# A change to a kernel

A Trainium2 kernel in Tile for eight cores. Each change is traced through the code before it is run; then its result is given, and at the end why.

## The inputs

From the reference program:

~~~python
D_MODEL = 1024
BATCH = 1
SEQ = 256
DEPTH = 2
CHUNK = 64
Q_BLOCK = 128
N_A_LAYERS = DEPTH // 2
N_B_LAYERS = DEPTH - N_A_LAYERS
DIFF_HEAD_DIM = 64
DIFF_V_DIM = 2 * DIFF_HEAD_DIM
DIFF_HEADS = D_MODEL // DIFF_V_DIM
DIFF_WIDTH = DIFF_HEADS * DIFF_V_DIM
MLA_NOPE_DIM = 128
MLA_ROPE_DIM = 64
MLA_V_DIM = 128
MLA_HEADS = D_MODEL // MLA_V_DIM
MLA_Q_RANK = 384
MLA_KV_RANK = 256
ROPE_BASE = 10000.0
N_EXPERTS = 32
N_GROUPS = 8
TOP_K = 2
EXPERT_FF = 256
NORM_EPS = 1e-5
DEEPNORM_ALPHA = (2 * DEPTH) ** 0.25
DEEPNORM_BETA = (8 * DEPTH) ** -0.25
kernel_name = 'hybrid_diffattn_mla_moe_deepnorm'
_drawn_inputs = setup_float32
def setup_float32(seed: int = 0) -> dict:
    key = jax.random.key(0)
    ks = jax.random.split(key, 19)
    d = D_MODEL
    def nrm(k, shape, scale):
        return jax.random.normal(k, shape, dtype=jnp.float32) * scale
    return {
        'x': nrm(ks[0], (BATCH, SEQ, d), 1.0),
        'diff_w_qkv': nrm(ks[1], (N_A_LAYERS, d, 3 * DIFF_WIDTH), d ** -0.5),
        'diff_lambda': nrm(ks[2], (N_A_LAYERS, 4, DIFF_HEAD_DIM), 0.1),
        'diff_subln_g': 1.0 + nrm(ks[3], (N_A_LAYERS, DIFF_V_DIM), 0.01),
        'diff_w_o': nrm(ks[4], (N_A_LAYERS, DIFF_WIDTH, d), DEEPNORM_BETA * DIFF_WIDTH ** -0.5),
        'mla_w_kv_a': nrm(ks[5], (d, MLA_KV_RANK + MLA_ROPE_DIM), d ** -0.5),
        'mla_kv_norm_g': 1.0 + nrm(ks[6], (MLA_KV_RANK,), 0.01),
        'mla_w_kv_b': nrm(ks[7], (MLA_KV_RANK, MLA_HEADS * (MLA_NOPE_DIM + MLA_V_DIM)), MLA_KV_RANK ** -0.5),
        'mla_w_q_a': nrm(ks[8], (N_B_LAYERS, d, MLA_Q_RANK), d ** -0.5),
        'mla_q_norm_g': 1.0 + nrm(ks[9], (N_B_LAYERS, MLA_Q_RANK), 0.01),
        'mla_w_q_b': nrm(ks[10], (N_B_LAYERS, MLA_Q_RANK, MLA_HEADS * (MLA_NOPE_DIM + MLA_ROPE_DIM)), MLA_Q_RANK ** -0.5),
        'mla_w_o': nrm(ks[11], (N_B_LAYERS, MLA_HEADS * MLA_V_DIM, d), DEEPNORM_BETA * (MLA_HEADS * MLA_V_DIM) ** -0.5),
        'router_w': nrm(ks[12], (d, N_EXPERTS), d ** -0.5),
        'router_b': nrm(ks[13], (N_EXPERTS,), 0.01),
        'moe_w_gate': nrm(ks[14], (DEPTH, N_EXPERTS, d, EXPERT_FF), d ** -0.5),
        'moe_w_up': nrm(ks[15], (DEPTH, N_EXPERTS, d, EXPERT_FF), d ** -0.5),
        'moe_w_down': nrm(ks[16], (DEPTH, N_EXPERTS, EXPERT_FF, d), DEEPNORM_BETA * EXPERT_FF ** -0.5),
        'ln_g': 1.0 + nrm(ks[17], (DEPTH, 2, d), 0.01),
        'ln_b': nrm(ks[18], (DEPTH, 2, d), 0.01),
    }
def setup_float32(seed=0):
    import zlib
    import numpy as np
    out = dict(_drawn_inputs(seed))
    spreads = {}
    factors = {'diff_subln_g': 8.0, 'mla_kv_norm_g': 8.0, 'mla_q_norm_g': 8.0}
    for name, (base, spread) in spreads.items():
        noise = np.random.default_rng([zlib.crc32(name.encode()), seed]).standard_normal(out[name].shape)
        drawn = base * np.exp(spread * noise) if base else spread * noise
        out[name] = jnp.asarray(drawn.astype(out[name].dtype))
    for name, factor in factors.items():
        out[name] = (out[name] * factor).astype(out[name].dtype)
    return out
def setup_inputs():
    return {k: jnp.asarray(v).astype(jnp.bfloat16) for k, v in setup_float32(0).items()}
~~~

## The kernel

This version passes the check below. Parts that the changes do not touch are left out, as marked.

~~~python
import math
import numpy as np
import ml_dtypes
import concourse.bass as bass
from concourse import mybir
F32 = mybir.dt.float32
BF = mybir.dt.bfloat16
F16 = mybir.dt.float16
U32 = mybir.dt.uint32
ACT = mybir.ActivationFunctionType
ALU = mybir.AluOpType
AX = mybir.AxisListType
EPS = 1e-5
ALPHA = 4.0 ** 0.25
LAM0 = 0.8 - 0.6 * math.exp(0.0)
QSCALE = 192.0 ** -0.5
GROUPS = [list(range(8))]
CAP = 64
MB = 4
def input_shard_spec():
    c = ("core_a", "core_b", "hbm")
    return {
        "mla_w_kv_b": (None, c),
        "mla_w_q_b": (None, None, c),
        "moe_w_gate": (None, c, None, None),
        "moe_w_up": (None, c, None, None),
        "moe_w_down": (None, c, None, None),
    }
def _bias_table():
    q = np.arange(128)
    out = np.zeros((9, 128, 384), np.float32)
# ... lines 32 to 40 left out
    return out.astype(ml_dtypes.bfloat16)
def _rope_np():
    inv = 10000.0 ** (-np.arange(0, 64, 2, dtype=np.float64) / 64)
    ang = np.arange(256, dtype=np.float64)[None, :] * inv[:, None]
    c, s = np.cos(ang), np.sin(ang)
    return np.concatenate([c, c, -s, s], axis=0).astype(np.float32)
def kernel(tc, ins, outs):
# ... lines 48 to 61 left out
    ):
        def psB(shape=(128, 512), dtype=F32):
            return pp.tile(list(shape), dtype, name="psb", tag="B", bufs=7)
        def after(a, b, sync=True):
            kind = mybir.DependencyClass.Sync if sync else mybir.DependencyClass.NoSync
            why = mybir.DependencyReason.DATA if sync else mybir.DependencyReason.SCHED_ONLY
            tc.add_manual_dep(a.ins, b.ins.name, mybir.DependencyInfo(kind, why))
        def warm(n, dep, src=None):
            src = on512[:] if src is None else src
            w = pp.tile([128, 512], F32, name="warm", tag="W", bufs=1)
            f = src.shape[-1]
            for i in range(n):
                m = nc.tensor.matmul(w[:, 0:f], onesh[:], src, start=True, stop=True, skip_group_check=True)
                if i == 0 and dep is not None:
                    after(m, dep, dep.ins.engine != m.ins.engine)
        chain = []
        stream = []
        def issue(n=None, gate=None, window=4):
            for a in [stream.pop(0) for _ in range(len(stream) if n is None else n)]:
                d = nc.sync.dma_start(out=a[0], in_=a[1])
                if gate is not None:
                    after(d, gate)
                if len(a) == 2:
                    if len(chain) >= window:
                        after(d, chain[-window])
                    chain.append(d)
        onesh = wp.tile([128, 128], F16, name="onesh")
        nc.vector.memset(onesh[:], 1.0)
        onesb = wp.tile([128, 128], BF, name="onesb")
        nc.vector.memset(onesb[:], 1.0)
        ones1 = wp.tile([128, 128], F32, name="ones1")
        nc.vector.memset(ones1[:], 1.0)
        def eye(t, ones):
            nc.gpsimd.affine_select(
                out=t[:], in_=ones[:], pattern=[[1, 128]], compare_op=ALU.is_equal, fill=0.0, base=0, channel_multiplier=-1
            )
        idb = wp.tile([128, 128], BF, name="idb")
        eye(idb, onesb)
        xs = ap.tile([128, 2, 1024], BF, name="xs")
# ... lines 101 to 103 left out
        wqkv = [wp.tile([128, 8, 128], BF, name=f"wqkv{j}") for j in range(3)]
        wsrc = ins["diff_w_qkv"][0].rearrange("(k p) f -> p k f", p=128)
        def load_qkv(j, c):
            nc.sync.dma_start(out=wqkv[j][:, c], in_=wsrc[:, c, bass.ds(pid_sp * 128 + j * 1024, 128)])
        load_qkv(0, slice(0, 8))
        load_qkv(1, slice(0, 4))
        load_qkv(1, slice(4, 8))
        bias0 = wp.tile([128, 384], BF, name="bias0")
        nc.sync.dma_start(out=bias0[:], in_=biasd[bass.ds(pid_sp, 1)].rearrange("o p f -> p (o f)"))
        lamt = wp.tile([128, 2, 2, 64], BF, name="lamt")
# ... lines 114 to 118 left out
        prow = wp.tile([96, 128], BF, name="prow")
        nc.vector.memset(prow[:], 0.0)
        lnr = wp.tile([32, 256], BF, name="lnr")
        wo = wp.tile([128, 8, 1024], BF, name="wo0", tag="wo")
        wosrc = ins["diff_w_o"][0].rearrange("(h p) d -> p h d", p=128)
        rwb = wp.tile([128, 8, 32], BF, name="rwb")
        rb = wp.tile([32, 32], BF, name="rb")
        xq = ap.tile([128, 256], BF, name="xq")
        wqa = wp.tile([128, 8, 384], BF, name="wqa")
        wkva = wp.tile([128, 8, 320], BF, name="wkva")
        csh = wp.tile([128, 32], F32, name="csh")
        c2 = wp.tile([128, 384], F32, name="c2")
        bias1 = wp.tile([128, 384], BF, name="bias1")
        wqb = wp.tile([128, 3, 192], BF, name="wqb")
        wkvb = wp.tile([128, 2, 256], BF, name="wkvb")
        moes = []
        def moe_stream(l):
            ws = [
                (
                    wp.tile([128, 8, 256], BF, name=f"wg{l}{e}", tag="wg", bufs=MB),
                    wp.tile([128, 8, 256], BF, name=f"wu{l}{e}", tag="wu", bufs=MB),
                    wp.tile([128, 2, 1024], BF, name=f"wd{l}{e}", tag="wd", bufs=MB),
                )
                for e in range(4)
            ]
            for e in range(4):
                for i, n in enumerate(("moe_w_gate", "moe_w_up")):
                    src = ins[n][l, e].rearrange("(c p) f -> p c f", p=128)
                    for j in (slice(0, 4), slice(4, 8)):
                        stream.append((ws[e][i][:, j], src[:, j]))
            for e in range(4):
                src = ins["moe_w_down"][l, e].rearrange("(j p) d -> p j d", p=128)
                for j in range(2):
                    stream.append((ws[e][2][:, j], src[:, j]))
            moes.append(ws)
        small = [
            (prow[64:65, :], ins["diff_subln_g"][:, :]),
            (prow[0:32, :], ins["ln_g"].rearrange("l i (c p) -> (l i c) p", p=128)),
            (prow[32:64, :], ins["ln_b"].rearrange("l i (c p) -> (l i c) p", p=128)),
            (prow[65:68, :], ins["mla_q_norm_g"][0].rearrange("(c p) -> c p", p=128)),
            (prow[68:70, :], ins["mla_kv_norm_g"].rearrange("(c p) -> c p", p=128)),
# ... lines 160 to 163 left out
        ]
        small += [(xq[32 * q : 32 * q + 32, :], ins["x"][0][bass.ds(pid_sp * 32, 32), q * 256 : q * 256 + 256]) for q in range(4)]
        for h in range(8):
            stream.append((wo[:, h], wosrc[:, h]))
            stream += [a + (0,) for a in small[2 * h : 2 * h + 2]]
        n_wo = len(stream)
        moe_stream(0)
        for w, n in ((wqa, ins["mla_w_q_a"][0]), (wkva, ins["mla_w_kv_a"])):
            src = n.rearrange("(c p) f -> p c f", p=128)
            for j in (slice(0, 4), slice(4, 8)):
                stream.append((w[:, j], src[:, j]))
        stream += [
            (csh[:], cshd[bass.ds(pid_sp, 1)].rearrange("o p f -> p (o f)")),
            (wkvb[:], ins["mla_w_kv_b"].rearrange("(c p) f -> p c f", p=128)),
# ... lines 178 to 182 left out
        idf = wp.tile([128, 128], F32, name="idf")
        eye(idf, ones1)
        idh = wp.tile([128, 128], F16, name="idh")
        nc.gpsimd.tensor_copy(out=idh[:], in_=idb[:])
        esh = wp.tile([128, 2, 32], F16, name="esh")
        nc.vector.memset(esh[:], 0.0)
        blkf = wp.tile([128, 128], F32, name="blkf")
        pick = wp.tile([32, 8, 4, 32], BF, name="pick")
        pm1 = wp.tile([128, 2], F32, name="pm1")
        nc.vector.memset(pm1[:, 0:1], 1.0)
        nc.vector.memset(pm1[:, 1:2], -1.0)
        eps3 = wp.tile([128, 3], F32, name="eps3")
# ... lines 195 to 197 left out
        mhalf = wp.tile([128, 1], F32, name="mhalf")
        nc.vector.memset(mhalf[:], -0.5)
        nc.scalar.preload_act_table_set("exp_and_others")
        iota2 = wp.tile([128, 2 * CAP], F32, name="iota2")
        nc.gpsimd.iota(iota2[:], [[0, 2], [1, CAP]], base=0, channel_multiplier=0, allow_small_or_imprecise_dtypes=True)
        tri = wp.tile([128, 128], F16, name="tri")
# ... lines 204 to 206 left out
        nc.gpsimd.memset(pick[:], 1.0)
        nc.gpsimd.affine_select(
            out=pick[:], in_=pick[:], pattern=[[-4, 8], [-1, 4], [0, 32]], compare_op=ALU.is_equal, fill=0.0, base=0, channel_multiplier=1
        )
        on512 = wp.tile([128, 512], F16, name="on512")
        nc.gpsimd.memset(on512[:], 1.0)
        warm(24, None, onesh[:])
        i32 = wp.tile([32, 4, 32], BF, name="i32")
        nc.vector.tensor_copy(out=i32[:], in_=idb[0:32, 0:32].unsqueeze(1).to_broadcast([32, 4, 32]))
        i16 = wp.tile([16, 8, 16], BF, name="i16")
        nc.vector.tensor_copy(out=i16[:], in_=idb[0:16, 0:16].unsqueeze(1).to_broadcast([16, 8, 16]))
        bps = psB((128, 144))
        i32f = i32[:].rearrange("k q t -> k (q t)")
        i16f = i16[:].rearrange("k q t -> k (q t)")
        nc.tensor.matmul(bps[:, 0:128], i32f, i32f, start=True, stop=True)
        nc.tensor.matmul(bps[:, 128:144], i16f, i16[:, 0, :], start=True, stop=True)
        nc.scalar.mul(out=blkf[:], in_=bps[:, 0:128], mul=1.0 / 1024)
        for h in range(2):
            nc.scalar.copy(out=esh[:, h, 16 * h : 16 * h + 16], in_=bps[:, 128:144])
        xT = ap.tile([128, 8, 256], BF, name="xT")
# ... lines 227 to 234 left out
        S = [psB((128, 256)) for _ in range(4)]
        KR = [(0, 128), (128, 384)]
        qps = psB((128, 256))
        kps = psB((128, 256))
        for j, ps in ((0, qps), (1, kps)):
            for c in range(8):
                nc.tensor.matmul(ps[:], wqkv[j][:, c, :], xT[:, c, :], start=(c == 0), stop=(c == 7))
        for t, (a, b) in enumerate(KR):
            for cp in range(2):
                nc.tensor.matmul(S[2 * t + cp][:, 0 : b - a], idb[:], bias0[:, a:b], start=True, stop=False, skip_group_check=True)
        qT = ap.tile([128, 256], F32, name="qT")
        kT = ap.tile([128, 256], F32, name="kT")
        nc.scalar.mul(out=qT[:], in_=qps[:], mul=0.125)
        nc.vector.tensor_copy(out=kT[:], in_=kps[:])
        for t, (a, b) in enumerate(KR):
            for cp in range(2):
                r = slice(cp * 64, cp * 64 + 64)
                nc.tensor.matmul(
                    S[2 * t + cp][:, 0 : b - a], qT[r, t * 128 : (t + 1) * 128], kT[r, 0 : b - a], start=False, stop=True, skip_group_check=True
                )
        vp = psB((128, 2, 128))
# ... lines 256 to 260 left out
        v0 = ap.tile([128, 2, 128], F32, name="v0")
        def bct(a, n=8):
            return a.unsqueeze(1).to_broadcast([128, n, 32])
        def bcc(a, n=8):
            return a.unsqueeze(2).to_broadcast([128, n, 32])
        def exchange(dst, src, **kw):
            with tc.collective(replica_groups=GROUPS, shared_outs=[dst], sems=1) as cc:
                (recv,) = cc.sems
                inc = cc.remote_dma_broadcast_einops(dst, src, remote_sem=recv, **kw)
                cc.wait_inc(recv, inc, acquire=[dst])
        ln_sq, ln_mm = [], []
        def ln_stats(st):
            mv = psB((128, 3))
            ln_mm[:] = [nc.tensor.matmul(mv[:], blkf[:], st[:], start=True, stop=True)]
            mvs = kp.tile([128, 3], F32, name="mvs")
            nc.vector.tensor_tensor(out=mvs[:], in0=mv[:], in1=eps3[:], op=ALU.add)
            var = kp.tile([128, 1], F32, name="var")
            nc.vector.scalar_tensor_tensor(
                out=var[:], in0=mvs[:, 0:1], scalar=mvs[:, 1:2], in1=mvs[:, 2:3], op0=ALU.mult, op1=ALU.add
            )
            rstd = kp.tile([128, 1], F32, name="rstd")
            nc.gpsimd.tensor_tensor(out=rstd[:], in0=var[:], in1=mhalf[:], op=ALU.pow)
            return mvs, rstd
        def ln_z(x, ps, alpha_in1=None):
            st = kp.tile([128, 3], F32, name="st")
            z = kp.tile([128, 256], F32, name="z")
            nc.vector.scalar_tensor_tensor(
                out=z[:], in0=x[:], scalar=ALPHA, in1=ps[:], op0=ALU.mult, op1=ALU.add, accum_out=st[:, 0:1]
            )
            nc.gpsimd.tensor_scalar(out=st[:, 1:2], in0=st[:, 0:1], scalar1=-1.0, scalar2=None, op0=ALU.mult)
            junk = kp.tile([128, 256], F32, name="junk")
            ln_sq[:] = [nc.scalar.activation(out=junk[:], in_=z[:], func=ACT.Square, accum_out=st[:, 2:3])]
            return z, st
        def ln_attn(x, ps, l, x1, x1h):
            z, st = ln_z(x, ps)
            zTp = psB((128, 8, 32))
            for j in range(2):
                nc.tensor.transpose(zTp[:, 4 * j : 4 * j + 4, :].rearrange("p q t -> p (q t)"), z[:, j * 128 : (j + 1) * 128], idf[:])
            zT = kp.tile([128, 8, 32], F32, name="zT")
            nc.vector.tensor_copy(out=zT[:], in_=zTp[:])
            mvs, rstd = ln_stats(st)
            L = psB((32, 32))
            for i in range(8):
                nc.tensor.matmul(L[:], zT[:, i, :], grw[l][:, 2 * (i % 4) + i // 4, :], start=(i == 0), stop=(i == 7))
            zg = kp.tile([128, 256], F32, name="zg")
            nc.vector.scalar_tensor_tensor(
                out=zg[:], in0=z[:], scalar=mvs[:, 1:2], in1=gbt[:, 0, 2 * l], op0=ALU.add, op1=ALU.mult
            )
            lg1 = kp.tile([32, 32], F32, name="lg1")
            nc.vector.scalar_tensor_tensor(
                out=lg1[:], in0=grow[l][:], scalar=mvs[0:32, 1:2], in1=L[:], op0=ALU.mult, op1=ALU.add
            )
            lg2 = kp.tile([32, 32], F32, name="lg2")
            nc.vector.scalar_tensor_tensor(
                out=lg2[:], in0=lg1[:], scalar=rstd[0:32, 0:1], in1=brow[l][:], op0=ALU.mult, op1=ALU.add
            )
            x1h_i = nc.vector.scalar_tensor_tensor(
                out=x1h[:], in0=zg[:], scalar=rstd[:, 0:1], in1=gbt[:, 1, 2 * l], op0=ALU.mult, op1=ALU.add
            )
            zs = kp.tile([128, 256], F32, name="zs")
            nc.gpsimd.tensor_scalar(out=zs[:], in0=zg[:], scalar1=rstd[:, 0:1], scalar2=None, op0=ALU.mult)
            nc.gpsimd.tensor_tensor(out=x1[:], in0=zs[:], in1=gbt[:, 1, 2 * l], op=ALU.add)
            ln_sq.append(x1h_i)
            return lg2
        def ln_moe(x1, f, l, dst):
            z, st = ln_z(x1, f)
            mvs, rstd = ln_stats(st)
            zg = kp.tile([128, 256], F32, name="zg")
            nc.vector.scalar_tensor_tensor(
                out=zg[:], in0=z[:], scalar=mvs[:, 1:2], in1=gbt[:, 0, 2 * l + 1], op0=ALU.add, op1=ALU.mult
            )
            nc.vector.scalar_tensor_tensor(
                out=dst[:], in0=zg[:], scalar=rstd[:, 0:1], in1=gbt[:, 1, 2 * l + 1], op0=ALU.mult, op1=ALU.add
            )
        def out_proj(zq, w, lhs):
            first = None
            for n, (h, o) in enumerate(lhs):
                for q in range(4):
                    m = nc.tensor.matmul(
                        zq[32 * q : 32 * q + 32, :], o, w[:, h, q * 256 : q * 256 + 256],
                        start=(n == 0), stop=(n == len(lhs) - 1), skip_group_check=True,
                    )
                    first = first or m
            return first
        def moe(l, lgt, x1h, weights):
            xg = kp.tile([128, 8, 256], F16, name="xg")
            rr = kp.tile([128, 2, 8], F16, name="rr")
            rs = kp.tile([32, 8, 8], F16, name="rs")
            th = kp.tile([32, 8, 4], F32, name="rth")
            nc.scalar.activation(out=th[:].rearrange("p g e -> p (g e)"), in_=lgt[:], func=ACT.Tanh, scale=0.5)
            sel = kp.tile([32, 8, 4], F32, name="sel")
            nc.vector.scalar_tensor_tensor(out=sel[:], in0=th[:], scalar=0.5, in1=rbh[:], op0=ALU.mult, op1=ALU.add)
            hi = kp.tile([32, 8, 2], F32, name="rhi")
            pr = kp.tile([32, 8, 2], F32, name="rpr")
            lo = kp.tile([32, 8, 2], F32, name="rlo")
# ... lines 356 to 358 left out
            t1 = kp.tile([32, 8], F32, name="t1")
            nc.vector.tensor_tensor(out=t1[:], in0=hi[:, :, 0], in1=hi[:, :, 1], op=ALU.add)
            t2 = kp.tile([32, 8], F32, name="t2")
            nc.vector.tensor_tensor(out=t2[:], in0=pr[:, :, 0], in1=pr[:, :, 1], op=ALU.max)
            t3 = kp.tile([32, 8], F32, name="t3")
            nc.vector.tensor_tensor(out=t3[:], in0=hi[:, :, 0], in1=hi[:, :, 1], op=ALU.min)
            t4 = kp.tile([32, 8], F32, name="t4")
            nc.vector.tensor_tensor(out=t4[:], in0=lo[:, :, 0], in1=lo[:, :, 1], op=ALU.max)
            gs = kp.tile([32, 8], F32, name="gs")
            nc.vector.tensor_tensor(out=gs[:], in0=t1[:], in1=t2[:], op=ALU.max)
            sec = kp.tile([32, 8], F32, name="sec")
            nc.vector.tensor_tensor(out=sec[:], in0=t3[:], in1=t4[:], op=ALU.max)
            gm = kp.tile([32, 1], F32, name="gm")
            nc.vector.tensor_reduce(out=gm[:], in_=gs[:], axis=AX.X, op=ALU.max)
            sig = kp.tile([32, 8, 4], F32, name="sig")
            nc.vector.tensor_scalar(out=sig[:], in0=th[:], scalar1=0.5, scalar2=0.5, op0=ALU.mult, op1=ALU.add)
            pk = kp.tile([32, 8, 4], F32, name="pk")
            nc.vector.tensor_tensor(
                out=pk[:], in0=sel[:], in1=sec[:].unsqueeze(2).to_broadcast([32, 8, 4]), op=ALU.is_ge
            )
            ws = kp.tile([32, 8, 4], F32, name="ws")
            nc.vector.tensor_tensor(out=ws[:], in0=pk[:], in1=sig[:], op=ALU.mult)
            cu = kp.tile([32, 8, 4], F32, name="cu")
            ssum = kp.tile([32, 1], F32, name="ssum")
            nc.vector.scalar_tensor_tensor(
                out=cu[:],
                in0=gs[:].unsqueeze(2).to_broadcast([32, 8, 4]),
                scalar=gm[:, 0:1],
                in1=ws[:],
                op0=ALU.is_ge,
                op1=ALU.mult,
                accum_out=ssum[:],
            )
            nc.vector.tensor_scalar(out=rs[:, :, 4], in0=gs[:], scalar1=gm[:, 0:1], scalar2=None, op0=ALU.is_ge)
            rinv = kp.tile([32, 1], F32, name="rinv")
            nc.vector.reciprocal(out=rinv[:], in_=ssum[:])
            nc.gpsimd.memset(rs[:, :, 5:8], 0.0)
            g_rs = nc.vector.tensor_scalar(
                out=rs[:, :, 0:4], in0=cu[:], scalar1=rinv[:, 0:1], scalar2=0.5, op0=ALU.mult, op1=ALU.mult
            )
            with tc.collective(replica_groups=GROUPS, shared_outs=[xg[:], rr[:]], sems=2) as cc:
                sx, sr = cc.sems
                ix = cc.remote_dma_broadcast_einops(xg[:], x1h[:], remote_sem=sx, repeat="R (g t) f -> S (R t) g f", sizes={"g": 8})
                ir = cc.remote_dma_broadcast_einops(rr[:], rs[:], remote_sem=sr, rearrange="R (h t) S f -> S (R t) h f", sizes={"h": 2})
                cc.wait_inc(sr, ir, acquire=[rr[:]])
                cc.wait_inc(sx, ix, acquire=[xg[:]])
            warm(8, ln_sq[1])
            pos = psB((128, 4))
            g_rr = nc.tensor.matmul(pos[:, 0:2], tri[:], rr[:, :, 4], start=True, stop=False, skip_group_check=True)
            nc.tensor.matmul(pos[:, 1:2], onesh[:], rr[:, 0, 4:5], start=False, stop=True, skip_group_check=True)
            nc.tensor.matmul(pos[:, 2:3], onesh[:], rr[:, 0, 4:5], start=True, stop=False, skip_group_check=True)
            nc.tensor.matmul(pos[:, 2:3], onesh[:], rr[:, 1, 4:5], start=False, stop=True, skip_group_check=True)
            off = kp.tile([128, 2], F32, name="off")
            nc.vector.tensor_scalar(out=off[:], in0=rr[:, :, 4], scalar1=-1024.0, scalar2=1024.0, op0=ALU.mult, op1=ALU.add)
            ps_ = kp.tile([128, 2], F32, name="ps_")
            nc.vector.tensor_tensor(out=ps_[:], in0=off[:], in1=pos[:, 0:2], op=ALU.add)
            cnt = kp.tile([1, 1], mybir.dt.int32, name="cnt")
            fs = kp.tile([128, 2, 2, 512], F16, name="fs")
            def one_pass(k):
                if k:
                    nc.vector.tensor_scalar(out=ps_[:], in0=ps_[:], scalar1=float(-CAP), scalar2=None, op0=ALU.add)
                pm = kp.tile([128, 2, 2 * CAP], F16, name="pm")
                for h in range(2):
                    nc.vector.tensor_scalar(out=pm[:, h], in0=iota2[:], scalar1=ps_[:, h : h + 1], scalar2=None, op0=ALU.is_equal)
                xc = kp.tile([128, 8, CAP], F16, name="xc")
                for half in range(2):
# ... lines 425 to 439 left out
                hs = kp.tile([128, 4, 2, CAP], F16, name="hs")
                for e in range(4):
# ... lines 442 to 450 left out
                    tt = kp.tile([128, 2, CAP], F32, name="tt", bufs=2)
                    nc.scalar.activation(out=tt[:], in_=gp[:], func=ACT.Tanh, scale=0.5)
                    if e == 0:
# ... lines 454 to 463 left out
                        wbs = kp.tile([128, 4, CAP], F32, name="wbs")
# ... lines 465 to 468 left out
                        pt = kp.tile([128, 2, 128], F16, name="pt")
                        nc.scalar.copy(out=pt[:], in_=pmt[:])
                    sl = kp.tile([128, 2, CAP], F32, name="sl", bufs=2)
                    nc.vector.scalar_tensor_tensor(
                        out=sl[:], in0=tt[:], scalar=1.0, in1=gp[:], op0=ALU.add, op1=ALU.mult
                    )
                    sw = kp.tile([128, 2, CAP], F32, name="sw", bufs=2)
                    nc.vector.tensor_tensor(
                        out=sw[:], in0=sl[:], in1=wbs[:, e].unsqueeze(1).to_broadcast([128, 2, CAP]), op=ALU.mult
                    )
                    hs0 = nc.vector.tensor_tensor(out=hs[:, e], in0=sw[:], in1=up[:], op=ALU.mult)
                    if e == 0 and k == 0:
                        after(nc.vector.tensor_copy(out=cnt[:], in_=pos[0:1, 2:3]), hs0, False)
                ys = kp.tile([128, 512], F16, name="ys")
                yps = [psB((128, 256)) for _ in range(2)]
                for es_ in ((0,), (1,), (2,), (3,)):
                    for a in range(2):
                        for e in es_:
                            for j in range(2):
                                for n in range(2):
                                    nc.tensor.matmul(
                                        yps[a][n * CAP : (n + 1) * CAP, :],
                                        hs[:, e, j],
                                        weights[e][2][:, j, n * 512 + a * 256 : n * 512 + a * 256 + 256],
                                        start=(e == 0 and j == 0),
                                        stop=(e == 3 and j == 1),
                                        skip_group_check=True,
                                    )
                nc.vector.tensor_copy(out=ys[:, 0:256], in_=yps[0][:])
                nc.scalar.copy(out=ys[:, 256:512], in_=yps[1][:])
                for a in range(2):
                    fp = [psB((128, 2, 256)) for _ in range(2)]
                    for h in range(2):
                        for n in range(2):
                            nc.tensor.matmul(
                                fp[n][:, h],
                                pt[n * CAP : (n + 1) * CAP, h, :],
                                ys[n * CAP : (n + 1) * CAP, a * 256 : a * 256 + 256],
                                start=True,
                                stop=True,
                            )
                    for n in range(2):
                        dst = fs[:, :, n, a * 256 : a * 256 + 256]
                        if k:
                            nc.vector.tensor_tensor(out=dst, in0=dst, in1=fp[n][:], op=ALU.add)
                        elif n == 0:
                            nc.vector.tensor_copy(out=dst, in_=fp[n][:])
                        else:
                            last_fs.append(nc.scalar.copy(out=dst, in_=fp[n][:]))
            last_fs = []
            one_pass(0)
            nreg = nc.values_load(cnt[0:1, 0:1], min_val=0, max_val=256)
            with tc.If(nreg > CAP):
                with tc.For_i(1, 256 // CAP, 1):
                    one_pass(1)
            fr = kp.tile([128, 2, 1024], F16, name="fr")
            exchange(fr[:], fs[:].rearrange("p h n f -> p h (n f)"), rearrange="R (S t) h f -> S (R t) h f")
            fsum = psB((128, 256))
            for h in range(2):
                for q in range(4):
                    nc.tensor.matmul(
                        fsum[32 * q : 32 * q + 32, :], esh[:, h], fr[:, h, q * 256 : q * 256 + 256], start=(h == 0), stop=(h == 1), skip_group_check=True
                    )
            return fsum
        lprod = ap.tile([128, 2, 64], F32, name="lprod")
        nc.gpsimd.tensor_tensor(out=lprod[:], in0=lamt[:, :, 0, :], in1=lamt[:, :, 1, :], op=ALU.mult)
        lsum = ap.tile([128, 2], F32, name="lsum")
        nc.vector.tensor_reduce(out=lsum[:], in_=lprod[:], axis=AX.X, op=ALU.add)
        lexp = ap.tile([128, 2], F32, name="lexp")
        nc.scalar.activation(out=lexp[:], in_=lsum[:], func=ACT.Exp)
        neglam = ap.tile([128, 1], F32, name="neglam")
        nc.vector.tensor_scalar(
            out=neglam[:], in0=lexp[:, 1:2], scalar1=lexp[:, 0:1], scalar2=-LAM0, op0=ALU.subtract, op1=ALU.add
        )
        nm = ap.tile([128, 4], F32, name="nm")
        sm = ap.tile([128, 4], F32, name="sm")
        P = ap.tile([128, 2, 384], F32, name="P")
        am = ap.tile([128, 384], F32, name="am")
        rt = ap.tile([128, 2], F32, name="rt")
        epsS = ap.tile([128, 2], F32, name="epsS")
        aT = ap.tile([128, 384], F32, name="aT")
# ... lines 550 to 556 left out
        nc.scalar.copy(out=v0[:], in_=vp[:])
# ... lines 558 to 572 left out
        par = wp.tile([128, 96], F32, name="par")
# ... lines 574 to 576 left out
        subg = wp.tile([128, 1], F32, name="subg")
        nc.vector.tensor_scalar(out=subg[:], in0=par[:, 64:65], scalar1=1.0 - LAM0, scalar2=None, op0=ALU.mult)
        oss = ap.tile([128, 2], F32, name="oss")
        orstd = ap.tile([128, 2], F32, name="orstd")
        on = ap.tile([128, 2, 128], F32, name="on")
        ojunk = ap.tile([128, 128], F32, name="ojunk")
# ... lines 583 to 592 left out
        osend = ap.tile([128, 8, 2, 32], F16, name="osend")
# ... lines 594 to 604 left out
        orecv = ap.tile([128, 8, 64], F16, name="orecv")
        exchange(orecv[:], osend[:].rearrange("p s h t -> p s (h t)"), rearrange="R p S f -> S p R f")
        gbt = wp.tile([128, 2, 4, 256], BF, name="gbt")
# ... lines 608 to 617 left out
        rbh = wp.tile([32, 8, 4], F32, name="rbh")
# ... lines 619 to 622 left out
        for l in range(2):
            gw = wp.tile([128, 8, 32], F32, name=f"grw{l}")
            gwi = nc.gpsimd.tensor_tensor(out=gw[:], in0=rwb[:], in1=bcc(par[:, l * 16 : l * 16 + 8]), op=ALU.mult)
            after(gwi, pw, False)
            bw = kp.tile([128, 8, 32], F32, name="brw")
            bwi = nc.gpsimd.tensor_tensor(out=bw[:], in0=rwb[:], in1=bcc(par[:, 32 + l * 16 : 32 + l * 16 + 8]), op=ALU.mult)
            after(bwi, gwi, False)
            gbs = kp.tile([128, 2, 32], F32, name="gbs")
# ... lines 631 to 635 left out
            rw_s = wp.tile([32, 2, 32], F32, name=f"rows{l}")
            nc.vector.tensor_copy(out=rw_s[:].rearrange("p a e -> p (a e)"), in_=rows[:])
            grw.append(gw)
            grow.append(rw_s[:, 0])
            brow.append(rw_s[:, 1])
        hps = psB((128, 256))
        first = out_proj(hps, wo, [(h, orecv[:, h, i * 32 : i * 32 + 32]) for h in range(8) for i in range(2)])
        (moe0,) = moes
        x1 = ap.tile([128, 256], F32, name="x1")
        x1h = ap.tile([128, 256], F16, name="x1h")
        lg0 = ln_attn(xq, hps, 0, x1, x1h)
        f0 = moe(0, lg0, x1h, moe0)
        ssf = c2[:, 0:128]
        csq = c2[:, 128:384]
        wo1 = wp.tile([128, 8, 1024], BF, name="wo1", tag="wo")
        wosrc1 = ins["mla_w_o"][0].rearrange("(h p) d -> p h d", p=128)
        stream += [(wo1[:, h], wosrc1[:, h]) for h in range(8)]
        moe_stream(1)
        issue()
        moe1 = moes[1]
        x2 = ap.tile([128, 256], F32, name="x2")
        ln_moe(x1, f0, 0, x2)
        wkr = wp.tile([128, 8, 128], BF, name="wkr")
        wqr = wp.tile([128, 3, 128], BF, name="wqr")
        def rotate(dst, src, o, dep):
            for a, b, n in ((0, o, 64), (64, o + 32, 32), (96, o, 32)):
                after(nc.scalar.copy(out=dst[:, :, a : a + n], in_=src[:, :, b : b + n]), dep, False)
        rotate(wkr, wkva, 256, ln_sq[0])
        warm(4, ln_mm[0])
# ... lines 665 to 668 left out
        x2s = ap.tile([128, 8, 2, 32], F16, name="x2s")
# ... lines 670 to 684 left out
        lraw = ap.tile([128, 6, 32], F32, name="lraw")
        nc.vector.tensor_reduce(out=lraw[:], in_=lat[:].rearrange("p i (h t) -> p i t h", h=2), axis=AX.X, op=ALU.add)
        lsq = ap.tile([128, 5, 32], F32, name="lsq")
        nc.scalar.activation(out=lsq[:, 0:3], in_=lraw[:, 0:3], func=ACT.Square, scale=384.0 ** -0.5)
        nc.scalar.activation(out=lsq[:, 3:5], in_=lraw[:, 3:5], func=ACT.Square, scale=256.0 ** -0.5)
        lss = ap.tile([128, 2, 32], F32, name="lss")
# ... lines 691 to 693 left out
        kcs = ap.tile([128, 32], F32, name="kcs")
# ... lines 695 to 699 left out
        lr = ap.tile([128, 64], F32, name="lr")
        ln = ap.tile([128, 5, 32], F32, name="ln")
# ... lines 702 to 706 left out
        nc.vector.reciprocal(out=lr[:], in_=lr[:])
        lk = ap.tile([128, 192], F16, name="lk")
        lq = ap.tile([128, 192], F16, name="lq")
        lk4 = lk[:, 0:128].rearrange("p (c h t) -> p c h t", c=2, h=2)
        lq4 = lq[:].rearrange("p (c h t) -> p c h t", c=3, h=2)
        nc.scalar.copy(out=lk[:].bitcast(F32)[:, 64:96], in_=krp[:])
# ... lines 713 to 715 left out
        nc.scalar.copy(out=lq4[:, :, 0, :], in_=ln[:, 0:3])
# ... lines 717 to 722 left out
        gk = ap.tile([128, 8, 192], F16, name="gk")
        gq = ap.tile([128, 8, 192], F16, name="gq")
        def u32(t):
            return t[:].rearrange("p r f -> p (r f)").bitcast(U32).rearrange("p (r f) -> p r f", r=8)
        with tc.collective(replica_groups=GROUPS, shared_outs=[u32(gk), u32(gq)], sems=2) as cc:
            s0, s1 = cc.sems
            i0 = cc.remote_dma_broadcast_einops(u32(gk), lk[:].bitcast(U32), remote_sem=s0, repeat="R p f -> S p R f")
            i1 = cc.remote_dma_broadcast_einops(u32(gq), lq[:].bitcast(U32), remote_sem=s1, repeat="R p f -> S p R f")
            cc.wait_inc(s0, i0, acquire=[u32(gk)])
            cc.wait_inc(s1, i1, acquire=[u32(gq)])
        krD = ap.tile([128, 8, 32], F32, name="krD")
        nc.gpsimd.tensor_copy(out=krD[:], in_=gk[:].rearrange("p r f -> p (r f)").bitcast(F32).rearrange("p (r f) -> p r f", r=8)[:, :, 64:96])
        def lat_in(ch, part):
            if ch >= 3:
                o = (ch - 3) * 64 + part * 32
                return gk[:, :, o : o + 32]
            o = ch * 64 + part * 32
            return gq[:, :, o : o + 32]
# ... lines 741 to 746 left out
        k1 = ap.tile([128, 256], F32, name="k1")
# ... lines 748 to 757 left out
        q1 = ap.tile([128, 256], F32, name="q1")
        nc.scalar.mul(out=q1[:], in_=qps1[0][:], mul=QSCALE)
        qr = ap.tile([128, 256], F32, name="qr")
        nc.vector.tensor_tensor(out=qr[:], in0=qps1[1][:], in1=csq, op=ALU.mult)
        ckc = ap.tile([128, 2, 8, 32], F16, name="ckc")
# ... lines 763 to 777 left out
        v1 = ap.tile([128, 2, 128], F16, name="v1")
        nm1 = ap.tile([128, 2], F32, name="nm1")
        sm1 = ap.tile([128, 2], F32, name="sm1")
        P1 = ap.tile([128, 384], F32, name="P1")
        p1 = ap.tile([128, 384], F16, name="p1")
        pT = ap.tile([128, 384], F16, name="pT")
# ... lines 784 to 789 left out
        nc.scalar.copy(out=v1[:], in_=vp1[:])
# ... lines 791 to 800 left out
        os1 = ap.tile([128, 8, 32], F16, name="os1")
        g4 = nc.vector.tensor_copy(out=os1[:].rearrange("p s t -> p (s t)"), in_=oT1[:])
        or1 = ap.tile([128, 8, 32], F16, name="or1")
        exchange(or1[:], os1[:], rearrange="R p S f -> S p R f")
        warm(2, pv1)
        hp1 = psB((128, 256))
        out_proj(hp1, wo1, [(h, or1[:, h, :]) for h in range(8)])
        x3 = ap.tile([128, 256], F32, name="x3")
        x3h = ap.tile([128, 256], F16, name="x3h")
        lg1_ = ln_attn(x2, hp1, 1, x3, x3h)
        f1 = moe(1, lg1_, x3h, moe1)
        x4 = ap.tile([128, 256], BF, name="x4")
        ln_moe(x3, f1, 1, x4)
        og = ap.tile([128, 8, 256], BF, name="og")
        with tc.collective(replica_groups=GROUPS, shared_outs=[og[32 * i : 32 * i + 32] for i in range(4)], sems=4) as cc:
            incs = []
            for i in range(4):
                r = slice(i * 32, i * 32 + 32)
                incs.append(cc.remote_dma_broadcast_einops(og[r], x4[r, :], remote_sem=cc.sems[i], repeat="R p f -> S p R f"))
            for i in range(4):
                cc.wait_inc(cc.sems[i], incs[i], acquire=[og[i * 32 : i * 32 + 32]])
        for g in range(4):
            eng = nc.sync if g % 2 == 0 else nc.scalar
# ... lines 824 to 828 left out
~~~

## The check

Each version is built for the chip and then run in the instruction-level simulator with its race detector on. The run must end, and the outputs must be finite and agree with the reference within bounds. A version can fail by a data race, a semaphore race, a deadlock, NaN or inf, wrong values, a read of memory that it has not written, or a refusal by the build. The simulator fills memory that was never written with NaN and refuses most reads of bytes that still belong to an earlier tile. Tile gives a tile its slot at its first write; tiles of one tag take their slots in the order in which the code first writes them, while other ready work may be reordered; a deadlock over slots is found when the kernel is built. The race detector takes semaphore waits and drains, with what follows from them, as order. Queue order serves between TensorE's matmuls and transposes, except in the row-tile case below; on another engine it does not order a compute instruction's write after an earlier compute instruction's read, whatever the distance. It also counts as data races, when nothing orders them, two engines on one PSUM bank and 32-partition quadrant, reads included; two matmuls from different row tiles of one tiling mode into one bank and quadrant; and two Pool instructions in which different Q7 cores both read or both write the same 16 partitions, the cores being counted from each operand's start partition. A wait on an engine's compute instruction covers its earlier compute instructions. Most reads of SBUF or PSUM bytes last written under another tensor's name are refused, padding included.

## Change 1, to the kernel above

~~~diff
--- before.py
+++ after.py
@@ -76,7 +76,7 @@
                     after(m, dep, dep.ins.engine != m.ins.engine)
         chain = []
         stream = []
-        def issue(n=None, gate=None, window=4):
+        def issue(n=None, gate=None, window=3):
             for a in [stream.pop(0) for _ in range(len(stream) if n is None else n)]:
                 d = nc.sync.dma_start(out=a[0], in_=a[1])
                 if gate is not None:
@@ -165,9 +165,11 @@
         small += [(xq[32 * q : 32 * q + 32, :], ins["x"][0][bass.ds(pid_sp * 32, 32), q * 256 : q * 256 + 256]) for q in range(4)]
         for h in range(8):
             stream.append((wo[:, h], wosrc[:, h]))
-            stream += [a + (0,) for a in small[2 * h : 2 * h + 2]]
+            stream += [a + (0,) for a in small[h : h + 1]]
         n_wo = len(stream)
         moe_stream(0)
+        for i, a in enumerate(small[8:]):
+            stream.insert(n_wo + 2 * i + 1, a + (0,))
         for w, n in ((wqa, ins["mla_w_q_a"][0]), (wkva, ins["mla_w_kv_a"])):
             src = n.rearrange("(c p) f -> p c f", p=128)
             for j in (slice(0, 4), slice(4, 8)):
@@ -213,6 +215,8 @@
         warm(24, None, onesh[:])
         i32 = wp.tile([32, 4, 32], BF, name="i32")
         nc.vector.tensor_copy(out=i32[:], in_=idb[0:32, 0:32].unsqueeze(1).to_broadcast([32, 4, 32]))
+        i32f2 = wp.tile([32, 4, 32], F32, name="i32f2")
+        nc.gpsimd.tensor_scalar(out=i32f2[:], in0=i32[:], scalar1=2.0, scalar2=None, op0=ALU.mult)
         i16 = wp.tile([16, 8, 16], BF, name="i16")
         nc.vector.tensor_copy(out=i16[:], in_=idb[0:16, 0:16].unsqueeze(1).to_broadcast([16, 8, 16]))
         bps = psB((128, 144))
@@ -244,8 +248,8 @@
                 nc.tensor.matmul(S[2 * t + cp][:, 0 : b - a], idb[:], bias0[:, a:b], start=True, stop=False, skip_group_check=True)
         qT = ap.tile([128, 256], F32, name="qT")
         kT = ap.tile([128, 256], F32, name="kT")
-        nc.scalar.mul(out=qT[:], in_=qps[:], mul=0.125)
-        nc.vector.tensor_copy(out=kT[:], in_=kps[:])
+        qTi = nc.scalar.mul(out=qT[:], in_=qps[:], mul=0.125)
+        kTi = nc.vector.tensor_copy(out=kT[:], in_=kps[:])
         for t, (a, b) in enumerate(KR):
             for cp in range(2):
                 r = slice(cp * 64, cp * 64 + 64)
@@ -281,12 +285,17 @@
             rstd = kp.tile([128, 1], F32, name="rstd")
             nc.gpsimd.tensor_tensor(out=rstd[:], in0=var[:], in1=mhalf[:], op=ALU.pow)
             return mvs, rstd
-        def ln_z(x, ps, alpha_in1=None):
+        def ln_z(x, ps, rinv=None):
             st = kp.tile([128, 3], F32, name="st")
             z = kp.tile([128, 256], F32, name="z")
-            nc.vector.scalar_tensor_tensor(
-                out=z[:], in0=x[:], scalar=ALPHA, in1=ps[:], op0=ALU.mult, op1=ALU.add, accum_out=st[:, 0:1]
-            )
+            if rinv is None:
+                nc.vector.scalar_tensor_tensor(
+                    out=z[:], in0=x[:], scalar=ALPHA, in1=ps[:], op0=ALU.mult, op1=ALU.add, accum_out=st[:, 0:1]
+                )
+            else:
+                nc.vector.scalar_tensor_tensor(
+                    out=z[:], in0=ps[:], scalar=rinv[:, 0:1], in1=x[:], op0=ALU.mult, op1=ALU.add, accum_out=st[:, 0:1]
+                )
             nc.gpsimd.tensor_scalar(out=st[:, 1:2], in0=st[:, 0:1], scalar1=-1.0, scalar2=None, op0=ALU.mult)
             junk = kp.tile([128, 256], F32, name="junk")
             ln_sq[:] = [nc.scalar.activation(out=junk[:], in_=z[:], func=ACT.Square, accum_out=st[:, 2:3])]
@@ -322,8 +331,8 @@
             nc.gpsimd.tensor_tensor(out=x1[:], in0=zs[:], in1=gbt[:, 1, 2 * l], op=ALU.add)
             ln_sq.append(x1h_i)
             return lg2
-        def ln_moe(x1, f, l, dst):
-            z, st = ln_z(x1, f)
+        def ln_moe(xa, f, l, dst):
+            z, st = ln_z(xa, *f)
             mvs, rstd = ln_stats(st)
             zg = kp.tile([128, 256], F32, name="zg")
             nc.vector.scalar_tensor_tensor(
@@ -370,31 +379,23 @@
             nc.vector.tensor_tensor(out=sec[:], in0=t3[:], in1=t4[:], op=ALU.max)
             gm = kp.tile([32, 1], F32, name="gm")
             nc.vector.tensor_reduce(out=gm[:], in_=gs[:], axis=AX.X, op=ALU.max)
-            sig = kp.tile([32, 8, 4], F32, name="sig")
-            nc.vector.tensor_scalar(out=sig[:], in0=th[:], scalar1=0.5, scalar2=0.5, op0=ALU.mult, op1=ALU.add)
             pk = kp.tile([32, 8, 4], F32, name="pk")
             nc.vector.tensor_tensor(
                 out=pk[:], in0=sel[:], in1=sec[:].unsqueeze(2).to_broadcast([32, 8, 4]), op=ALU.is_ge
             )
             ws = kp.tile([32, 8, 4], F32, name="ws")
-            nc.vector.tensor_tensor(out=ws[:], in0=pk[:], in1=sig[:], op=ALU.mult)
-            cu = kp.tile([32, 8, 4], F32, name="cu")
+            nc.vector.scalar_tensor_tensor(out=ws[:], in0=th[:], scalar=1.0, in1=pk[:], op0=ALU.add, op1=ALU.mult)
             ssum = kp.tile([32, 1], F32, name="ssum")
+            nc.vector.tensor_scalar(out=rs[:, :, 4], in0=gs[:], scalar1=gm[:, 0:1], scalar2=None, op0=ALU.is_ge)
+            nc.gpsimd.memset(rs[:, :, 5:8], 0.0)
             nc.vector.scalar_tensor_tensor(
-                out=cu[:],
+                out=rs[:, :, 0:4],
                 in0=gs[:].unsqueeze(2).to_broadcast([32, 8, 4]),
                 scalar=gm[:, 0:1],
                 in1=ws[:],
                 op0=ALU.is_ge,
                 op1=ALU.mult,
                 accum_out=ssum[:],
-            )
-            nc.vector.tensor_scalar(out=rs[:, :, 4], in0=gs[:], scalar1=gm[:, 0:1], scalar2=None, op0=ALU.is_ge)
-            rinv = kp.tile([32, 1], F32, name="rinv")
-            nc.vector.reciprocal(out=rinv[:], in_=ssum[:])
-            nc.gpsimd.memset(rs[:, :, 5:8], 0.0)
-            g_rs = nc.vector.tensor_scalar(
-                out=rs[:, :, 0:4], in0=cu[:], scalar1=rinv[:, 0:1], scalar2=0.5, op0=ALU.mult, op1=ALU.mult
             )
             with tc.collective(replica_groups=GROUPS, shared_outs=[xg[:], rr[:]], sems=2) as cc:
                 sx, sr = cc.sems
@@ -403,17 +404,20 @@
                 cc.wait_inc(sr, ir, acquire=[rr[:]])
                 cc.wait_inc(sx, ix, acquire=[xg[:]])
             warm(8, ln_sq[1])
+            rsum = psB((128, 1))
+            rsm = nc.tensor.matmul(rsum[:], i32f2[:].rearrange("k q t -> k (q t)"), ssum[:], start=True, stop=True)
             pos = psB((128, 4))
             g_rr = nc.tensor.matmul(pos[:, 0:2], tri[:], rr[:, :, 4], start=True, stop=False, skip_group_check=True)
             nc.tensor.matmul(pos[:, 1:2], onesh[:], rr[:, 0, 4:5], start=False, stop=True, skip_group_check=True)
             nc.tensor.matmul(pos[:, 2:3], onesh[:], rr[:, 0, 4:5], start=True, stop=False, skip_group_check=True)
             nc.tensor.matmul(pos[:, 2:3], onesh[:], rr[:, 1, 4:5], start=False, stop=True, skip_group_check=True)
+            after(rsm, g_rr, False)
             off = kp.tile([128, 2], F32, name="off")
             nc.vector.tensor_scalar(out=off[:], in0=rr[:, :, 4], scalar1=-1024.0, scalar2=1024.0, op0=ALU.mult, op1=ALU.add)
             ps_ = kp.tile([128, 2], F32, name="ps_")
             nc.vector.tensor_tensor(out=ps_[:], in0=off[:], in1=pos[:, 0:2], op=ALU.add)
             cnt = kp.tile([1, 1], mybir.dt.int32, name="cnt")
-            fs = kp.tile([128, 2, 2, 512], F16, name="fs")
+            fs = kp.tile([128, 2, 2, 2, 256], F16, name="fs")
             def one_pass(k):
                 if k:
                     nc.vector.tensor_scalar(out=ps_[:], in0=ps_[:], scalar1=float(-CAP), scalar2=None, op0=ALU.add)
@@ -478,22 +482,23 @@
                     )
                     hs0 = nc.vector.tensor_tensor(out=hs[:, e], in0=sw[:], in1=up[:], op=ALU.mult)
                     if e == 0 and k == 0:
+                        rinv = kp.tile([128, 1], F32, name="rinv")
+                        after(nc.vector.reciprocal(out=rinv[:], in_=rsum[:]), hs0, False)
+                        rinvs.append(rinv)
                         after(nc.vector.tensor_copy(out=cnt[:], in_=pos[0:1, 2:3]), hs0, False)
                 ys = kp.tile([128, 512], F16, name="ys")
                 yps = [psB((128, 256)) for _ in range(2)]
-                for es_ in ((0,), (1,), (2,), (3,)):
-                    for a in range(2):
-                        for e in es_:
-                            for j in range(2):
-                                for n in range(2):
-                                    nc.tensor.matmul(
-                                        yps[a][n * CAP : (n + 1) * CAP, :],
-                                        hs[:, e, j],
-                                        weights[e][2][:, j, n * 512 + a * 256 : n * 512 + a * 256 + 256],
-                                        start=(e == 0 and j == 0),
-                                        stop=(e == 3 and j == 1),
-                                        skip_group_check=True,
-                                    )
+                for e, a in ((0, 0), (0, 1), (1, 0), (1, 1), (2, 0), (3, 0), (2, 1), (3, 1)):
+                    for j in range(2):
+                        for n in range(2):
+                            nc.tensor.matmul(
+                                yps[a][n * CAP : (n + 1) * CAP, :],
+                                hs[:, e, j],
+                                weights[e][2][:, j, n * 512 + a * 256 : n * 512 + a * 256 + 256],
+                                start=(e == 0 and j == 0),
+                                stop=(e == 3 and j == 1),
+                                skip_group_check=True,
+                            )
                 nc.vector.tensor_copy(out=ys[:, 0:256], in_=yps[0][:])
                 nc.scalar.copy(out=ys[:, 256:512], in_=yps[1][:])
                 for a in range(2):
@@ -508,34 +513,46 @@
                                 stop=True,
                             )
                     for n in range(2):
-                        dst = fs[:, :, n, a * 256 : a * 256 + 256]
+                        dst = fs[:, a, :, n]
                         if k:
                             nc.vector.tensor_tensor(out=dst, in0=dst, in1=fp[n][:], op=ALU.add)
                         elif n == 0:
                             nc.vector.tensor_copy(out=dst, in_=fp[n][:])
                         else:
-                            last_fs.append(nc.scalar.copy(out=dst, in_=fp[n][:]))
-            last_fs = []
+                            nc.scalar.copy(out=dst, in_=fp[n][:])
+            rinvs = []
             one_pass(0)
             nreg = nc.values_load(cnt[0:1, 0:1], min_val=0, max_val=256)
             with tc.If(nreg > CAP):
                 with tc.For_i(1, 256 // CAP, 1):
                     one_pass(1)
-            fr = kp.tile([128, 2, 1024], F16, name="fr")
-            exchange(fr[:], fs[:].rearrange("p h n f -> p h (n f)"), rearrange="R (S t) h f -> S (R t) h f")
+            fr = kp.tile([128, 2, 2, 512], F16, name="fr")
+            with tc.collective(replica_groups=GROUPS, shared_outs=[fr[:, a] for a in range(2)], sems=2) as cc:
+                incs = []
+                for a in range(2):
+                    incs.append(
+                        cc.remote_dma_broadcast_einops(
+                            fr[:, a], fs[:, a].rearrange("p h n f -> p h (n f)"), remote_sem=cc.sems[a], rearrange="R (S t) h f -> S (R t) h f"
+                        )
+                    )
+                for a in range(2):
+                    cc.wait_inc(cc.sems[a], incs[a], acquire=[fr[:, a]])
             fsum = psB((128, 256))
-            for h in range(2):
-                for q in range(4):
-                    nc.tensor.matmul(
-                        fsum[32 * q : 32 * q + 32, :], esh[:, h], fr[:, h, q * 256 : q * 256 + 256], start=(h == 0), stop=(h == 1), skip_group_check=True
-                    )
-            return fsum
+            for a in range(2):
+                for h in range(2):
+                    for n in range(2):
+                        q = 2 * n + a
+                        nc.tensor.matmul(
+                            fsum[32 * q : 32 * q + 32, :], esh[:, h], fr[:, a, h, n * 256 : n * 256 + 256], start=(h == 0), stop=(h == 1), skip_group_check=True
+                        )
+            return fsum, rinvs[0]
         lprod = ap.tile([128, 2, 64], F32, name="lprod")
         nc.gpsimd.tensor_tensor(out=lprod[:], in0=lamt[:, :, 0, :], in1=lamt[:, :, 1, :], op=ALU.mult)
         lsum = ap.tile([128, 2], F32, name="lsum")
-        nc.vector.tensor_reduce(out=lsum[:], in_=lprod[:], axis=AX.X, op=ALU.add)
+        lsi = nc.vector.tensor_reduce(out=lsum[:], in_=lprod[:], axis=AX.X, op=ALU.add)
+        after(lsi, kTi, False)
         lexp = ap.tile([128, 2], F32, name="lexp")
-        nc.scalar.activation(out=lexp[:], in_=lsum[:], func=ACT.Exp)
+        after(nc.scalar.activation(out=lexp[:], in_=lsum[:], func=ACT.Exp), qTi, False)
         neglam = ap.tile([128, 1], F32, name="neglam")
         nc.vector.tensor_scalar(
             out=neglam[:], in0=lexp[:, 1:2], scalar1=lexp[:, 0:1], scalar2=-LAM0, op0=ALU.subtract, op1=ALU.add
@@ -644,6 +661,8 @@
         x1 = ap.tile([128, 256], F32, name="x1")
         x1h = ap.tile([128, 256], F16, name="x1h")
         lg0 = ln_attn(xq, hps, 0, x1, x1h)
+        xa0 = ap.tile([128, 256], F32, name="xa0")
+        nc.gpsimd.tensor_scalar(out=xa0[:], in0=x1[:], scalar1=ALPHA, scalar2=None, op0=ALU.mult)
         f0 = moe(0, lg0, x1h, moe0)
         ssf = c2[:, 0:128]
         csq = c2[:, 128:384]
@@ -654,7 +673,7 @@
         issue()
         moe1 = moes[1]
         x2 = ap.tile([128, 256], F32, name="x2")
-        ln_moe(x1, f0, 0, x2)
+        ln_moe(xa0, f0, 0, x2)
         wkr = wp.tile([128, 8, 128], BF, name="wkr")
         wqr = wp.tile([128, 3, 128], BF, name="wqr")
         def rotate(dst, src, o, dep):
@@ -808,9 +827,11 @@
         x3 = ap.tile([128, 256], F32, name="x3")
         x3h = ap.tile([128, 256], F16, name="x3h")
         lg1_ = ln_attn(x2, hp1, 1, x3, x3h)
+        xa1 = ap.tile([128, 256], F32, name="xa1")
+        nc.gpsimd.tensor_scalar(out=xa1[:], in0=x3[:], scalar1=ALPHA, scalar2=None, op0=ALU.mult)
         f1 = moe(1, lg1_, x3h, moe1)
         x4 = ap.tile([128, 256], BF, name="x4")
-        ln_moe(x3, f1, 1, x4)
+        ln_moe(xa1, f1, 1, x4)
         og = ap.tile([128, 8, 256], BF, name="og")
         with tc.collective(replica_groups=GROUPS, shared_outs=[og[32 * i : 32 * i + 32] for i in range(4)], sems=4) as cc:
             incs = []
~~~

### Trace

1. Hunks in order.
 - `issue`: `window=4` becomes `window=3`.
 - `stream`: one `small` entry per `wo` head; `small[8:]` is inserted after `n_wo`, among the layer 0 expert loads.
 - `i32f2`: new F32 [32,4,32] tile in `wp`, written on Pool.
 - `qTi`, `kTi`: names for two evacuations.
 - `ln_z`/`ln_moe`: optional `rinv`, with the input pre-scaled by ALPHA.
 - `moe` router: `sig`, `cu`, the [32,1] `rinv` and `g_rs` go; `rs[:, :, 0:4]` is now unnormalised.
 - `rsum`: new PSUM tile of tag "B" (7 bufs), matmul `rsm`, edge `after(rsm, g_rr, False)`.
 - `fs`: reshaped to [128,2,2,2,256].
 - `one_pass`: new [128,1] `rinv`; the down matmuls are reordered.
 - Exchange: one `fr` transfer becomes two, on two semaphores; the `fsum` loops change.
 - `lsi`, `lexp`: NoSync edges.
 - `xa0`, `xa1`: new F32 [128,256] tiles in `ap`.

2. Window. Trip 0 to trip 2 get no edge. The fourth chained DMA is the first with `len(chain) >= 3`, and waits for `chain[-3]`, the first. A later chained DMA waits for the chained DMA three back. Every edge points to an already traced DMA, so the chain has no cycle.

3. Stream. Trip h=0 appends `wo[:, 0]` and `small[0]`; h=7 appends `wo[:, 7]` and `small[7]`, giving `n_wo` = 16. `small` has five printed entries, some left out, and four `xq` entries. The remainder goes to index 17, 19, and so on. Each insertion shifts the later ones by one, and the stride of 2 alternates expert pieces with small ones. Nothing is lost or doubled. Could `xq` or another small tile be read before its load is issued? The `issue(...)` calls before the first reads lie in omitted lines, so this stays open and is not counted as a fault.

4. `i32f2`. Pool reads SBUF bf16 `i32`, written by VectorE just before, and writes SBUF F32. No PSUM operand is involved, which Pool could not access. Its value is 2 at [k, q, t] where k = t, else 0. As the stationary operand it has K=32 and M=128. With moving `ssum` [32,1] the output at partition 32q+t is 2·ssum[t]. Both operands are F32 and start at partition 0.

5. Router arithmetic. Before: weight = 0.5·sig/Σsig. Now `ws` = (th+1)·pk = 2·sig on the picks. `ssum` = 2Σsig, `rsum` = 4Σsig, and the reciprocal is 1/(4Σsig). The product is 2·sig/(4Σsig) = 0.5·sig/Σsig, the same weight. The maximum in `rs` is 2, well inside F16. Columns 0:4 and 4 are written by VectorE and 5:8 by Pool, so all are covered before the broadcast. `accum_out` is F32. The values hold.

6. `ln_z` with `rinv`: z = ps·rinv + ALPHA·x. `xa0` is x1·ALPHA, written on Pool after `x1`. Only one tensor input is in PSUM (`ps`), which VectorE allows. Partition 32q+t of `rinv` matches `fsum[32q + t]`. `ln_attn` still calls `ln_z(x, ps)` and takes the old branch.

7. `rsum` and `pos`. The lines are now, in code order:
 `rsum = psB((128, 1))`
 `rsm = nc.tensor.matmul(rsum[:], ...)`
 `pos = psB((128, 4))`
 `g_rr = nc.tensor.matmul(pos[:, 0:2], tri[:], ...)`
 and afterwards `after(rsm, g_rr, False)`.
 Which way does the edge run? `after(a, b)` calls `add_manual_dep(a.ins, b.ins.name, ...)`. In `issue`, `after(d, chain[-window])` makes the new DMA `d` follow an older one, and `after(d, gate)` makes it follow a gate. The first argument therefore follows the second: `rsm` must be scheduled after `g_rr`.

8. Does anything force the opposite order? `psB` gives every tile `tag="B", bufs=7`, so `rsum` and `pos` share a tag. `rsm` is the only write of `rsum`, hence its first write. `g_rr` is the first write of `pos`; the three matmuls on columns 1:2 and 2:3 come later in code. Tiles of one tag are first written in the order in which the code writes them. `rsum` must thus receive its slot, at `rsm`, before `pos` can receive one, at `g_rr`. So `g_rr` is held for `rsm`, and the edge holds `rsm` for `g_rr`.

9. Could the cycle open? A free bank does not help: the hold on `g_rr` is the turn within the tag, not lack of a bank, so it remains with seven banks free. The edge being NoSync does not help either. It removes the semaphore, but the ordering is still imposed while the schedule is formed. Reordering of other ready work leaves both unready. `warm` uses tag "W" and gives no way round. No loop or condition protects the site: `moe(0, ...)` reaches it once on every build, and `moe(1, ...)` would repeat it.

10. Contrast with the other new edges. `after(lsi, kTi, False)`, `lexp` after `qTi`, and the reciprocal after `hs0` all name an instruction traced earlier. The reciprocal first-writes `rinv`, in SBUF and of its own tag. Only `rsm` names an instruction that comes later in code and opens a later tile of the same tag.

11. Bank pressure, apart from that cycle. `rsum` stays live until the reciprocal behind `hs0`, beside `pos`. Part of `one_pass` is left out, so the full count cannot be formed. The two long-lived banks leave five.

12. Down matmuls. The list (0,0),(0,1),(1,0),(1,1),(2,0),(3,0),(2,1),(3,1) covers each of eight pairs once. For each a, e runs 0,1,2,3, so start comes at e=0, j=0 and stop at e=3, j=1. The n halves write partitions 0-63 and 64-127, different quadrants, and `yps[0]` and `yps[1]` are different banks. By the Trainium skill's PSUM page, `first_mm` clears only the bank and quadrants written, so no group loses its bits.

13. `fs` and `fr`. `dst = fs[:, a, :, n]` is [128,2,256], matching `fp[n]`. `fs[:, a]` flattens to [128,2,512]. The receiver reads `fr[:, a, h, n*256:...]` with q = 2n + a, so column n·512 + a·256 = 256q as before. Each half has its own semaphore, increment and wait, and `fsum` is traced after both acquires. This closes.

14. Weighing. Arithmetic, exchange and accumulation agree with the earlier version. The stream cut is open through omitted lines, but would only show in a run. The contradiction of steps 7 to 9 is certain on every schedule and is met first, while the schedule is formed: `rsm` waits for `g_rr` by the added edge, and `g_rr` waits for `rsm` by the first-write order of tag "B". The forecast is a deadlock found at the build.

Verdict before the run: it deadlocks (chance of passing: 9 in 100).

### Result

The version deadlocked.

~~~text
concourse.bass_interp.DeadlockException: Deadlock detected!
Tile wg10_1212 (needed by I-1232, InstDMACopy from kernel.py::81) is waiting for a slot of tag 'wg' of pool 'wts' (bufs=4); all of that tag's slots are held by wg00_144, wg01_147, wg02_150, wg03_153.
Tile wu10_1213 (needed by I-1234, InstDMACopy from kernel.py::81) is waiting for a slot of tag 'wu' of pool 'wts' (bufs=4); all of that tag's slots are held by wu00_145, wu01_148, wu02_151, wu03_154.
If the tiles on a line above must be live at the same time, raise bufs= for their tag or give some of them another tag.
Core 0, ins I-636, InstMatmult from kernel.py::408 deadlocked waiting for instruction I-638, InstMatmult from kernel.py::410 to start in instruction I-636
Core 0, ins I-638, InstMatmult from kernel.py::410 deadlocked waiting for instruction I-636, InstMatmult from kernel.py::408 to start in instruction I-638
Core 0, ins I-639, InstMatmult from kernel.py::411 deadlocked waiting for instruction I-638, InstMatmult from kernel.py::410 to start in instruction I-639
Core 0, ins I-639, InstMatmult from kernel.py::411 deadlocked waiting for instruction I-636, InstMatmult from kernel.py::408 to start in instruction I-639
Core 0, ins I-640, InstMatmult from kernel.py::412 deadlocked waiting for instruction I-638, InstMatmult from kernel.py::410 to start in instruction I-640
Core 0, ins I-640, InstMatmult from kernel.py::412 deadlocked waiting for instruction I-639, InstMatmult from kernel.py::411 to start in instruction I-640
Core 0, ins I-640, InstMatmult from kernel.py::412 deadlocked waiting for instruction I-636, InstMatmult from kernel.py::408 to start in instruction I-640
Core 0, ins I-641, InstMatmult from kernel.py::413 deadlocked waiting for instruction I-639, InstMatmult from kernel.py::411 to start in instruction I-641
Core 0, ins I-641, InstMatmult from kernel.py::413 deadlocked waiting for instruction I-638, InstMatmult from kernel.py::410 to start in instruction I-641
[cut]
~~~

## Trying a fix

Steps 7 to 9 hold. I-636 (line 408) is `rsm`, I-638 (line 410) `g_rr`; I-639 to I-641 are the later `pos` matmuls. The `wg`/`wu` lines are consequences; the message is cut. The repair tried here traces `pos` and its writes first, keeping the intended edge.

~~~diff
--- before.py
+++ after.py
@@ -405,6 +405,4 @@
                 cc.wait_inc(sx, ix, acquire=[xg[:]])
             warm(8, ln_sq[1])
-            rsum = psB((128, 1))
-            rsm = nc.tensor.matmul(rsum[:], i32f2[:].rearrange("k q t -> k (q t)"), ssum[:], start=True, stop=True)
             pos = psB((128, 4))
             g_rr = nc.tensor.matmul(pos[:, 0:2], tri[:], rr[:, :, 4], start=True, stop=False, skip_group_check=True)
@@ -412,4 +410,6 @@
             nc.tensor.matmul(pos[:, 2:3], onesh[:], rr[:, 0, 4:5], start=True, stop=False, skip_group_check=True)
             nc.tensor.matmul(pos[:, 2:3], onesh[:], rr[:, 1, 4:5], start=False, stop=True, skip_group_check=True)
+            rsum = psB((128, 1))
+            rsm = nc.tensor.matmul(rsum[:], i32f2[:].rearrange("k q t -> k (q t)"), ssum[:], start=True, stop=True)
             after(rsm, g_rr, False)
             off = kp.tile([128, 2], F32, name="off")
~~~

`g_rr` now opens `pos` before `rsm` opens `rsum`, so the first-write order of tag "B" and `after(rsm, g_rr, False)` agree, in both `moe` calls. The operands and banks used stay the same in number. Two risks remain behind left-out lines: `rsum` and `pos` leave five of seven banks until `hs0`, and the moved `small` loads must still be issued before their readers. The arithmetic checks out, which makes a pass likely. Chance of passing: 85 in 100.

The patched version passed the check.

The pass confirms that the crossed order was the fault, and that the `wg` and `wu` waits went with it at unchanged `bufs`; the patched version was not run on a chip. The patch cures the fault. It gives up no part of the change: `after(rsm, g_rr, False)` stays, now agreeing with the tag's order. No printed line shows another place to mend. The pass does not prove any other hunk taken alone.

## Why change 1 failed

The deciding rule is the check's own: tiles of one tag are first written in the order in which the code writes them, and a manual edge, NoSync included, must not run against that order. Before the change `pos` had no `rsum` ahead of it in code, and no printed edge named its first writer, so neither half of this cycle existed.

On a chip. The build stops while the instructions are being ordered, so no program exists and nothing reaches a chip.

The trace in hindsight. The forecast was right, and by the real cause. Steps 7 and 8 decided it, and step 9 correctly ruled out free slots and the NoSync kind as ways out. Step 3 left open whether `xq` or another small tile is loaded before its first read, and step 11 left the bank total open, both because lines are left out. The patched version keeps that stream change and the long-lived `rsum`, so its pass settles both doubts for this check.

To carry over. When an added manual edge makes one tile's first writer follow another instruction, check whether that instruction first-writes a later tile of the same tag, or itself waits for such a first write. Tag order then runs against the edge, even when the edge is NoSync and slots are free.
